# A change to a kernel

A Trainium2 kernel in Tile. Each change is traced through the code before it is run; then its result is given, and at the end why.

## The inputs

From the reference program:

~~~python
D_MODEL = 1024
BATCH = 1
SEQ = 1024
DEPTH = 1
CHUNK = 64
Q_BLOCK = 128
MEM_LEN = 256
EPS = 1e-6
MLA_HEADS = 4
MLA_Q_RANK = 256
MLA_KV_RANK = 128
MLA_NOPE = 64
MLA_ROPE = 32
MLA_V = 128
ROPE_THETA = 10000.0
FOX_HEADS = 4
FOX_DIM = 64
CHK_HEADS = 4
CHK_DIM = 64
CHK_LEFT = 8
BAND = (CHK_LEFT + 1) * CHUNK
REL_MAX = 128
REL_SIZE = (CHUNK - 1) + REL_MAX + 1
A_WIDTH = MLA_HEADS * MLA_V
B_WIDTH = FOX_HEADS * FOX_DIM
C_WIDTH = CHK_HEADS * CHK_DIM
MIX_WIDTH = A_WIDTH + B_WIDTH + C_WIDTH
IN_SIZES = (MLA_Q_RANK, MLA_KV_RANK, MLA_ROPE,
            B_WIDTH, B_WIDTH, B_WIDTH, FOX_HEADS,
            C_WIDTH, C_WIDTH, C_WIDTH)
IN_WIDTH = sum(IN_SIZES)
IN_SPLIT_POINTS = tuple(int(v) for v in np.cumsum(IN_SIZES)[:-1])
CROSS_HEADS = 4
CROSS_DIM = 128
CROSS_WIDTH = CROSS_HEADS * CROSS_DIM
FFN_HIDDEN = ((-(-(8 * D_MODEL) // 3) + 255) // 256) * 256
DEPTH_2 = 2
N_A = DEPTH_2 // 2
N_B = DEPTH_2 - N_A
EXPAND = 2
A_WIDTH_2 = EXPAND * D_MODEL
def setup_inputs(seed=0):
    out = dict(first_inputs(seed))
    for name, value in second_inputs(seed + 1).items():
        if name != "x":
            out[name + "_2"] = value
    return out
def setup_inputs(seed=0):
    import zlib
    import numpy as np
    out = dict(_drawn_inputs(seed))
    spreads = {}
    factors = {'norm_cross': 8.0,
     'norm_mem': 8.0,
     'norm_g_2': 4.283,
     'ada_b_2': 3.867,
     'a_scale_2': 3.146,
     'kv_norm_g_2': 8.0,
     'kv_ada_b_2': 8.0,
     'b_sinks_2': 50.548,
     'rel_bias_2': 3.385}
    for name, (base, spread) in spreads.items():
        noise = np.random.default_rng([zlib.crc32(name.encode()), seed]).standard_normal(out[name].shape)
        drawn = base * np.exp(spread * noise) if base else spread * noise
        out[name] = jnp.asarray(drawn.astype(out[name].dtype))
    for name, factor in factors.items():
        out[name] = (out[name] * factor).astype(out[name].dtype)
    return out
~~~

## The kernel

This version passes the check below. Parts that the changes do not touch are left out, as marked.

~~~python
from contextlib import ExitStack, contextmanager, nullcontext
import concourse.bass as bass
import concourse.tile as tile
from concourse import mybir
from concourse._compat import with_exitstack
F32 = mybir.dt.float32
F32R = mybir.dt.float32r
BF16 = mybir.dt.bfloat16
AF = mybir.ActivationFunctionType
ALU = mybir.AluOpType
AX = mybir.AxisListType
PSUM = bass.MemoryType.PSUM
DRAM = bass.MemoryType.DRAM
S = 1024
HW = 512
# ... lines 16 to 29 left out
def run(*gens):
    for g in gens:
        for _ in g:
            pass
def chain(*gens):
    for g in gens:
        yield from g
def weave(main, fill=None, rate=0.0, bg=(), every=1, lower=nullcontext):
    credit, n = 0.0, 0
    bg = list(bg)
# ... lines 40 to 61 left out
def take(g, n):
    for _ in range(n):
        t = next(g, DONE)
        if t is DONE:
            return
        yield t
def mix(main, bg, every=1):
    for n, t in enumerate(main, 1):
# ... lines 70 to 75 stand in the diff
    V, A, G, T = nc.vector, nc.scalar, nc.gpsimd, nc.tensor
    cst = ctx.enter_context(tc.tile_pool(name="cst", bufs=1))
    tmpp = ctx.enter_context(tc.tile_pool(name="tmpp", bufs=3))
    smp = ctx.enter_context(tc.tile_pool(name="smp", bufs=23))
    wp = ctx.enter_context(tc.tile_pool(name="wp", bufs=3))
    dr = ctx.enter_context(tc.tile_pool(name="dr", bufs=1, space=DRAM))
# ... lines 82 to 87 left out
    def on(name, priority=0):
# ... lines 89 to 92 left out
    def tmp(name="tmp"):
        tmps[0] += 1
        second = tmps[0] % 5 in (1, 3) if lane[0] is None else lane[0] == "fill"
        return tmpp.tile([128, 528], F32, tag="tmp2" if second else "tmp", name=name, bufs=2 if second else 3)
    def mmtile(name="mm"):
        return ps_mm.tile([128, HW], F32, tag="mm", name=name)
    turn = [0]
    def wide(name="wd"):
        turn[0] += 1
        return sctile(name) if turn[0] % 5 else mmtile(name)
    def optile(name="op"):
        return ps_op.tile([128, HW], F32, tag="op", name=name)
    def sctile(name="sc"):
        return ps_sc.tile([128, HW], F32, tag="sc", name=name)
    def tptile(name="tp"):
        return ps_tp.tile([128, HW], F32, tag="tp", name=name)
    def small(w=8, name="sm"):
        if lane[0] == "fill":
            return smp.tile([128, 8], F32, tag="sm2", name=name, bufs=8)[:, :w]
# ... lines 112 to 144 stand in the diff
                (G if pool_split[0] else V).tensor_tensor(out=wl[:, sl], in0=raw[:, sl], in1=wh[:, sl].bitcast(F32),
                                                          op=ALU.subtract)
            wtile[key] = (wh, wl)
            wpos[1] += 1
            load_w(wpos[1] + 2)
    def getw(key):
# ... lines 151 to 157 stand in the diff
        for c in range(2):
            plan(("in_v", b, c), I["w_in_v"][b, c])
    plan("ukv", I["w_ukv"], 768)
    plan("uq", I["w_uq"])
# ... lines 162 to 167 left out
    for f in range(2):
        plan(("o_c", f), I["w_o_c"][f])
    for f in range(4):
        plan(("cq", f), I["w_cq"][f])
# ... lines 172 to 192 stand in the diff
        for s in range(2):
            for e in range(2 if (g, s) == (3, 1) else 1):
                plan(("z", g * 4 + s * 2, e), I["a_w_in"][16 + g * 4 + s * 2])
                plan(("z", g * 4 + s * 2 + 1, e), I["a_w_in"][16 + g * 4 + s * 2 + 1])
# ... lines 197 to 212 left out
    def split(h, l, src):
        A.activation(out=h, in_=src, func=AF.Copy)
        V.tensor_tensor(out=l, in0=src, in1=h.bitcast(F32), op=ALU.subtract)
    def gcopy(out, src):
        G.tensor_scalar(out=out, in0=src.bitcast(F32), scalar1=1.0, scalar2=1.0, op0=ALU.mult, op1=ALU.mult)
# ... lines 218 to 227 left out
    def mm3(ps, wh, wl, xh, xl, start, stop):
        ins = T.matmul(ps, lhsT=wh, rhs=xh, start=start, stop=False)
        for p in list(pins):
            p[0] -= 1
            if p[0] < 0:
                pins.remove(p)
                tc.add_manual_dep(ins.ins, p[1].name, mybir.DependencyInfo(
                    mybir.DependencyClass.NoSync, mybir.DependencyReason.DATA), reason="pin")
        T.matmul(ps, lhsT=wl, rhs=xh, start=False, stop=False)
        T.matmul(ps, lhsT=wh, rhs=xl, start=False, stop=stop)
# ... lines 238 to 240 left out
    ident = cst.tile([128, 128], F32, name="ident")
# ... lines 242 to 246 left out
    ada = cst.tile([128, 64], F32, name="ada")
# ... lines 248 to 251 left out
        def __init__(self, n, width=HW, eng=None, scale=None):
            self.n, self.width, self.eng, self.acc = n, width, eng or V, None
            self.scale = scale
        def add(self, a, i=0):
            kw = {} if self.scale is None else {"scale": self.scale(i)}
            if self.acc is None:
                self.acc = tmpp.tile([128, HW], F32, tag="acc", name="acc", bufs=3)[:, :self.width]
# ... lines 259 to 280 left out
        V.tensor_scalar(out=v, in0=ss, scalar1=1.0 / n, scalar2=eps, op0=ALU.mult, op1=ALU.add)
# ... lines 282 to 284 left out
        G.tensor_tensor(out=r, in0=v, in1=half[:, :v.shape[-1]], op=ALU.pow)
# ... lines 286 to 288 left out
        ps = (mmtile if lane[0] == "fill" else tptile)("spr")[:, :w]
# ... lines 290 to 295 left out
        A.activation(out=o, in_=ps, func=AF.Copy)
# ... lines 297 to 299 left out
        (eng or V).tensor_tensor(out=xn, in0=a, in1=r, op=ALU.mult)
# ... lines 301 to 306 left out
    def g_apply(aps, r, gains, X, shifts=None, k0=0):
        for i, a in enumerate(aps):
            apply_norm(a, r, gains(i), X[0][:, k0 + i, :], X[1][:, k0 + i, :], None if shifts is None else shifts(i))
            yield 0.0
    def order(nf, tail=2):
# ... lines 312 to 316 left out
    def g_dense(wsel, seq, kt, X, evac, ps_of=None, k0=0, first=None):
        first = first or (lambda f: wsel(f)[0])
        for f, hf in seq:
            key, off = wsel(f)
            wh, wl = getw(key)
            ps = (ps_of or wide)()
            Xh, Xl = X[hf]
            for k in range(kt):
                sl = slice(off + k * 128, off + (k + 1) * 128)
                mm3(ps, wh[:, sl], wl[:, sl], Xh[:, k0 + k, :], Xl[:, k0 + k, :], k == 0, k == kt - 1)
                if k == kt - 1:
                    evac(f, hf, ps)
                if k == min(1, kt - 1):
                    ahead(first(f))
                yield 0.65
# ... lines 332 to 334 left out
    d_v = dr.tile([8, 128, 512], F32, name="d_v")
    d_bc = dr.tile([4, 128, 384], F32, name="d_bc")
    d_bs = dr.tile([16, 128, 384], F32, name="d_bs")
# ... lines 338 to 343 stand in the diff
    maskb = afix.tile([128, 3, 128], BF16, name="maskb")
    chunkm = afix.tile([128, 128], F32, name="chunkm")
    yap = yast.enter_context(tc.tile_pool(name="yap", bufs=1, side="right"))
    ya = yap.tile([128, 4, S], F32, name="ya")
    keep = keepst.enter_context(tc.tile_pool(name="keep", bufs=1))
    def keep4(name, dt, rows=128):
# ... lines 350 to 360 left out
    X = [(xp.tile([128, 8, HW], F32R, name=f"xih{hf}"), xp.tile([128, 8, HW], F32R, name=f"xil{hf}"))
# ... lines 362 to 383 left out
        V.tensor_tensor(out=rope[0:64, hs(hf)], in0=rope[0:64, hs(hf)], in1=rx[0:64, hs(hf)], op=ALU.mult)
# ... lines 385 to 401 left out
        for hf in range(2):
# ... lines 403 to 419 left out
        mk = pool.tile([128, 3, 128], F32, name="mk")
        nc.sync.dma_start(out=mk, in_=I["k_masks"])
        oh = pool.tile([96, 2, 384], F32, name="oh")
# ... lines 423 to 428 left out
        A.activation(out=ta[0:4], in_=lf, func=AF.Abs)
        yield 0.0
        V.tensor_copy(out=maskb, in_=mk)
        V.tensor_copy(out=chunkm, in_=mk[:, 1, :])
        A.activation(out=ta[0:4], in_=ta[0:4], func=AF.Exp, scale=-1.0)
# ... lines 434 to 437 left out
        A.activation(out=ta[0:4], in_=ta[0:4], func=AF.Ln, bias=one4)
        bv = pool.tile([4, 384], F32, name="bv")
        V.tensor_copy(out=bv, in_=psb[:4, :384])
        V.tensor_scalar(out=bv, in0=bv, scalar1=psb[:4, 0:1], scalar2=None, op0=ALU.subtract)
        nc.sync.dma_start(out=d_bc, in_=bv.rearrange("h (o t) -> h o t", o=1).to_broadcast([4, 128, 384]))
        yield 0.0
        V.scalar_tensor_tensor(out=ta[0:4], in0=lf, scalar=0.0, in1=ta[0:4], op0=ALU.min, op1=ALU.subtract)
        V.tensor_scalar(out=ta[0:4], in0=ta[0:4], scalar1=-1.0, scalar2=None, op0=ALU.mult)
        V.tensor_tensor_scan(out=lf, data0=one4.to_broadcast([4, S]), data1=ta[0:4], initial=0.0, op0=ALU.mult, op1=ALU.add)
# ... lines 447 to 469 left out
    with tc.tile_pool(name="ring", bufs=1) as ring:
# ... lines 471 to 489 left out
        run(weave(g_dense(inw, [(3, 0), (3, 1)], 8, X, evac_in), bg=[gm], every=2))
    seq = [(f, hf) for f in range(4, 12) for hf in range(2)]
    with tc.tile_pool(name="aset", bufs=1) as aset:
# ... lines 493 to 500 left out
        for i, (ps, o, bias) in enumerate(segs):
# ... lines 502 to 515 left out
        for i, (ps, o, _) in enumerate(segs):
# ... lines 517 to 522 left out
        V.reciprocal(out=sm[:, 0:1], in_=sm[:, 0:1])
        G.tensor_scalar(out=p[:, :K], in0=p[:, :K], scalar1=sm[:, 0:1], scalar2=1.0, op0=ALU.mult, op1=ALU.mult)
    def g_attend(pool, rows, scores, maxes, exps, norm, items_after, live_max, head=None, ptb=2):
        groups, tpend, ppend, pmax, pexp = [], None, None, None, None
        r, u, live = 0, 0, 0
# ... lines 528 to 597 left out
        tiles, bg = {}, [None, None]
# ... lines 599 to 636 left out
        A.activation(out=t[a, :w], in_=ps[b, :w], func=AF.Copy)
        V.tensor_tensor(out=dst, in0=ps[a, :w], in1=t[a, :w], op=ALU.add)
    yb, yc = ya[:, 0:2, :], ya[:, 2:4, :]
    with tc.tile_pool(name="at", bufs=1, side="right") as at:
# ... lines 641 to 766 left out
                    t[seq[i]] = tmpp.tile([128, HW], F32, tag="acc", name="xt", bufs=3)
                    nc.sync.dma_start(out=t[seq[i]], in_=src[:, f, hs(hf)])
            load(0)
            def evac(f, hf, ps):
                load(seq.index((f, hf)) + 1)
                x_ = t.pop((f, hf))
                V.tensor_tensor(out=x_, in0=x_, in1=ps, op=ALU.add)
                nc.sync.dma_start(out=dst[:, f, hs(hf)], in_=x_)
# ... lines 775 to 815 left out
        def scores64(ps, h, qs, ks, more=()):
# ... lines 817 to 888 left out
        def g_fill():
# ... lines 890 to 894 left out
            Y = ysplit()
# ... lines 896 to 901 left out
            Y = ysplit()
# ... lines 903 to 913 left out
        Y = ysplit()
        gy = g_ynorm(yc, 2, 6, Y)
        run(weave(fill, bg=[gy], every=2))
# ... lines 917 to 936 stand in the diff
            self.gate, self.raw = gate, raw
        def __call__(self, f, hf, ps):
            if self.gate is None:
# ... lines 940 to 948 left out
        A.activation(out=X[hf][0][:, f, :], in_=xt(f, hf), func=AF.Copy, scale=gains(f))
        V.scalar_tensor_tensor(out=X[hf][1][:, f, :], in0=xt(f, hf), scalar=gains(f),
                               in1=X[hf][0][:, f, :].bitcast(F32), op0=ALU.mult, op1=ALU.subtract)
    def g_raw_split(hf, gains, X):
        for f in range(8):
            raw_split(f, hf, gains, X)
            yield 0.0
    def g_norm(nm, hf, gains, X, shifts=None):
        r = nm.rstd()
        yield 0.0
        yield from g_apply([xt(k, hf) for k in range(8)], r, gains, X, shifts)
    seqA, seqB = [(f, 0) for f in range(8)], [(f, 1) for f in range(8)]
    owc = lambda f: (("o_c", f // 4), (f % 4) * 256)
    X = [Xtile(), Xtile()]
    gn = lambda i: vc("norm_cross", i)
    res, rq = Residual(eng=G, raw=lambda f, hf: raw_split(f, hf, gn, X)), []
    oc0 = lambda f: ("o_c", 0)
    run(g_dense(owc, seqA, 2, Y, res, wide, first=oc0))
    slack[:] = P_QA
    rq.append(res.nm[0].rstd())
    run(g_dense(owc, seqB, 2, Y, res, wide, first=oc0))
# ... lines 970 to 972 left out
    with tc.tile_pool(name="cr", bufs=1) as cr:
# ... lines 974 to 1024 left out
            def norm(row, st):
                pt, sm = st
                V.reciprocal(out=sm, in_=sm)
                for e in range(2):
                    G.tensor_scalar(out=pt[:, e, :], in0=pt[:, e, :], scalar1=sm[:, e:e + 1], scalar2=1.0,
                                    op0=ALU.mult, op1=ALU.mult)
# ... lines 1031 to 1054 left out
        run(g_dense(cqw, [(0, 0), (1, 0), (0, 1), (1, 1)], 8, X, evac_q, first=lambda f: ("cq", 0)))
# ... lines 1056 to 1064 left out
        res = Residual()
        coA = g_dense(cow[0], seqA, 4, Xo, res, mmtile)
        run(weave(g_cross_half(1, Xo[1]), coA, 0.75))
        run(coA)
# ... lines 1069 to 1084 stand in the diff
            yield 0.0
            yield 0.0
            psb = tptile("psb")
            T.matmul(psb[:16, :384], lhsT=oh[0:32, 384:400], rhs=oh[0:32, 0:384], start=True, stop=True)
            yield 1.0
            bv = mk[0:16, 0:384]
# ... lines 1091 to 1103 stand in the diff
            for k in range(8):
                raw = raws.pop(k)
                if k == 0:
                    tc.keep_in_program_order(
                        V.tensor_scalar(out=acc, in0=raw, scalar1=cact[:, 0:1], scalar2=None, op0=ALU.mult))
                else:
                    V.scalar_tensor_tensor(out=acc, in0=raw, scalar=cact[:, k:k + 1], in1=acc,
# ... lines 1111 to 1175 stand in the diff
            V.scalar_tensor_tensor(out=ada[:, so:so + 8], in0=ada[:, so:so + 8], scalar=1.0, in1=vc(gname, gi, 8),
                                   op0=ALU.add, op1=ALU.mult)
        sums = [(Norm(1024), Norm(1024, eng=G, scale=lambda i: vc("final_norm", i))) for _ in range(2)]
        gg = smp.tile([128, 8], F32, tag="gg", name="gg", bufs=1)
        V.tensor_tensor(out=gg, in0=vc("final_norm", 0, 8), in1=ada[:, 8:16], op=ALU.mult)
        def add_sums(f, hf, ps):
# ... lines 1182 to 1184 left out
        def g_two_norms(hf, Xo, x5):
            slack[:] = P_TB if hf else P_TA
            v = [mean(nm.total(), 1024, e) for nm, e in zip(sums[hf], (EPS, 0.0))]
            V.scalar_tensor_tensor(out=v[1], in0=v[0], scalar=EPS, in1=v[1], op0=ALU.mult, op1=ALU.add)
            r2 = spread(power(v[1]))
            x5.append(power(v[0]))
            yield 0.0
            yield from g_apply([xt(k, hf) for k in range(8)], r2, lambda i: gg[:, i:i + 1], Xo,
                               lambda i: ada[:, i:i + 1])
        def g_x5(hf, x5):
            r1 = spread(x5[hf])
            yield 0.0
            for k in range(8):
# ... lines 1198 to 1207 stand in the diff
        Ph = pl.tile([128, 4, S], F32R, name="Ph")
        Pl = pl.tile([128, 4, S], F32R, name="Pl")
        carry = pl.tile([128, 4, 16], F32, name="carry")
        def evac_u(win, f, hf, ps):
            u = tmp("u")
            if hf == 0:
                V.memset(u[:, 0:16], 0.0)
            else:
                V.tensor_copy(out=u[:, 0:16], in_=carry[:, f, :])
            A.activation(out=u[:, 16:528], in_=ps, func=AF.Copy)
            if hf == 0:
                V.tensor_copy(out=carry[:, f, :], in_=u[:, 512:528])
            src, step, lo = u, 1, 17 - win
            while step < win:
                d = tmp("pd")
                lo += step
                V.tensor_tensor(out=d[:, lo - 1:528], in0=src[:, lo - 1:528], in1=src[:, lo - 1 - step:528 - step],
                                op=ALU.add)
                src = d
                step *= 2
            if hf == 0:
                V.tensor_tensor(out=src[:, 16:16 + win], in0=src[:, 16:16 + win], in1=cnt[:, 0:win], op=ALU.mult)
                V.tensor_scalar(out=src[:, 16:16 + win], in0=src[:, 16:16 + win], scalar1=float(win), scalar2=None,
                                op0=ALU.mult)
            V.scalar_tensor_tensor(out=u[:, 16:528], in0=src[:, 16:528], scalar=1.0 / win, in1=u[:, 16:528],
                                   op0=ALU.mult, op1=ALU.subtract)
            split(Ph[:, f, hs(hf)], Pl[:, f, hs(hf)], u[:, 16:528])
# ... lines 1235 to 1262 left out
        gate = Residual(norm=False, gate=lambda f: ada[:, 16 + f:17 + f])
# ... lines 1264 to 1273 left out
        for g in range(4):
# ... lines 1275 to 1278 left out
            gu = g_dense(lambda f: (("u", g * 4 + f), 0), useq, 8, X, lambda f, hf, ps: evac_u(win, f, hf, ps), wide,
                         first=(lambda f: ("u", 0 if f < 2 else f)) if g == 0 else None)
# ... lines 1281 to 1284 left out
            for s in range(2):
                last = (g, s) == (3, 1)
                Y = [pl.tile([128, 2, 2, HW], F32R, tag=f"Y{e}", name="Y") for e in "hl"]
                for e, halves in enumerate(((0,), (1,)) if last else ((0, 1),)):
# ... lines 1289 to 1291 left out
                    gz = g_dense(lambda f: (("z", g * 4 + s * 2 + f, e), 0), zseq, 8, X, evac_z, wide)
                    gy = chain(g_group(g, s, e, halves, Y),
                               g_aout(g, s, e, [(f, hf) for hf in halves for f in range(8)], Y, rg if last else gate))
# ... lines 1295 to 1301 stand in the diff
    pool_split[0] = True
    kv = ctx.enter_context(tc.tile_pool(name="kv", bufs=1))
    k1 = [kv.tile([128, S], F32R, name=f"k1{i}") for i in range(2)]
# ... lines 1305 to 1311 left out
        A.activation(out=k1[0][0:64, hs(hf)], in_=ps[0:64], func=AF.Copy)
        A.activation(out=k1[1][64:128, hs(hf)], in_=ps[64:128], func=AF.Copy)
        V.tensor_tensor(out=k2[0][0:64, hs(hf)], in0=ps[0:64], in1=k1[0][0:64, hs(hf)].bitcast(F32), op=ALU.subtract)
        V.tensor_tensor(out=k2[1][64:128, hs(hf)], in0=ps[64:128], in1=k1[1][64:128, hs(hf)].bitcast(F32), op=ALU.subtract)
# ... lines 1316 to 1320 left out
        A.activation(out=vt[hf], in_=ps, func=AF.Copy)
    def v_tokens(hf):
        tp = tptile("vtp")
# ... lines 1324 to 1326 left out
        t4 = slice(4 * hf, 4 * hf + 4)
        src = tp.rearrange("p (t h d) -> p t h d", t=4, h=2)
        A.activation(out=vv[:, t4, :, 0:64], in_=src, func=AF.Copy)
        V.tensor_tensor(out=vv[:, t4, :, 64:128], in0=src, in1=vv[:, t4, :, 0:64].bitcast(F32), op=ALU.subtract)
    r[1] = rg.nm[1].rstd()
    kw = lambda f: ("kv_k", 0)
    vw = lambda f: ("kv_v", 0)
# ... lines 1334 to 1340 stand in the diff
        hl = lambda t: (slice(64, 128), slice(0, 64)) if t >= 4 else (slice(0, 64), slice(64, 128))
        def evac_sq(t, hf, ps):
            hi, lo = hl(t)
# ... lines 1344 to 1351 left out
            zs_[t, hf] = tmpp.tile([128, HW], F32, tag="acc", name="zs", bufs=3)
# ... lines 1353 to 1357 left out
        def g_q(t, hf, first=None):
# ... lines 1359 to 1426 left out
            def get():
                if b % 2 == 0:
                    opt["o"] = optile("ops")
                return opt["o"]
# ... lines 1431 to 1452 left out
        gate = Residual(norm=False, gate=lambda f: ada[:, 40 + f:41 + f])
# ... lines 1454 to 1486 left out
                    next(stream)
                bst_load(t + 1)
        stream = g_stream()
# ... lines 1490 to 1496 stand in the diff
        run(g_q(0, 1), g_z(0, 1))
        run(weave(g_attend(sw, [(t, b) for t in range(8) for b in range(8)], s_scores, s_max, s_exp, s_norm, s_items, 4,
                           s_head),
                  stream, 2.0))
        run(stream)
        gate = Residual(gate=lambda f: ada[:, 40 + f:41 + f])
# ... lines 1503 to 1505 left out
        def g_fin(hf):
# ... lines 1507 to 1509 left out
            for k in range(8):
                t = tmp("fo")[:, :HW]
                V.scalar_tensor_tensor(out=t, in0=xt(k, hf), scalar=vc("final_g_2", k), in1=r, op0=ALU.mult, op1=ALU.mult)
                nc.sync.dma_start(out=out[:, k, hs(hf)], in_=t)
                yield 0.0
# ... lines 1515 to 1522 stand in the diff
    f32 = np.float32
    r = {}
    def ft(w, kt=None):
        K, F = w.shape
        return w.reshape(K // 128, 128, F // 128, 128).transpose(2, 1, 0, 3).reshape(F // 128, 128, K)
    def rows(w):
        return w.reshape(-1, 128, w.shape[1])
# ... lines 1530 to 1549 left out
    def several(w, n):
        return w.reshape(-1, n, 128, w.shape[2]).transpose(0, 2, 1, 3).reshape(-1, 128, n * w.shape[2])
    r["w_o_a"] = several(wo[:, :, 0:512], 2)
    r["w_o_b"] = several(wo[:, :, 512:768], 4)
    r["w_o_c"] = several(wo[:, :, 768:1024], 4)
    r["w_cq"] = ft(a["w_cq"][0])
# ... lines 1556 to 1562 stand in the diff
    gw = a["a_w_group_2"][0].reshape(4, 4, 128, 2, 2, 128)
    r["a_w_group"] = gw.transpose(0, 3, 2, 4, 1, 5).reshape(8, 128, 1024)
    r["a_w_out"] = rows(a["a_w_out_2"][0])
    r["w_kv_k"] = ft(a["w_kv_2"][:, :128])[0]
# ... lines 1567 to 1572 left out
    for n, (o, wd) in VCOLS.items():
# ... lines 1574 to 1592 left out
    oh = (np.arange(192)[:, None] == idx[None, :])
# ... lines 1594 to 1604 left out
def kernel(**inputs):
# ... lines 1606 to 1610 left out
    for name, a in _layout(inputs).items():
        arrays[f"in_{name}"] = a
        aps[name] = nc.dram_tensor(f"in_{name}", a.shape, F32, kind="ExternalInput").ap()
# ... lines 1614 to 1616 left out
    res = _run(nc, [arrays], core_ids=[0]).results[0]["out_0"]
    return _np.ascontiguousarray(res.transpose(2, 1, 0).reshape(1, S, 1024))
~~~

## The check

Each version is built for the chip and then run in the instruction-level simulator with its race detector on. The run must end, and the outputs must be finite and agree with the reference within bounds. A version can fail by a data race, a semaphore race, a deadlock, NaN or inf, wrong values, a read of memory that it has not written, or a refusal by the build. The simulator fills memory that was never written with NaN and refuses most reads of bytes that still belong to an earlier tile. Tile gives a tile its slot at its first write; tiles of one tag take their slots in the order in which the code first writes them, while other ready work may be reordered; a deadlock over slots is found when the kernel is built. The race detector takes semaphore waits and drains, with what follows from them, as order. Queue order serves between TensorE's matmuls and transposes, except in the row-tile case below; on another engine it does not order a compute instruction's write after an earlier compute instruction's read, whatever the distance. It also counts as data races, when nothing orders them, two engines on one PSUM bank and 32-partition quadrant, reads included; two matmuls from different row tiles of one tiling mode into one bank and quadrant; and two Pool instructions in which different Q7 cores both read or both write the same 16 partitions, the cores being counted from each operand's start partition. A wait on an engine's compute instruction covers its earlier compute instructions. Most reads of SBUF or PSUM bytes last written under another tensor's name are refused, padding included.

## Change 1, to the kernel above

~~~diff
--- before.py
+++ after.py
@@ -70,6 +70,11 @@
         yield t
         if n % every == 0:
             next(bg, None)
+class Tiles:
+    def __init__(self, tiles):
+        self.t = tiles
+    def __getitem__(self, i):
+        return self.t[i[1]][:, i[2]]
 @with_exitstack
 def tile_net(ctx: ExitStack, tc: tile.TileContext, I: dict, out: bass.AP):
     nc = tc.nc
@@ -112,33 +117,92 @@
         return smp.tile([128, 8], F32, tag="sm", name=name)[:, :w]
     def hs(hf):
         return slice(hf * HW, (hf + 1) * HW)
-    wlist, widx, wraw, wtile = [], {}, {}, {}
-    wpos = [0, 0]
-    wown = {}
-    def plan(key, src, n=1024, own=None):
+    wlist, widx, wraw, wtile, wring = [], {}, {}, {}, []
+    wpos, ring_n, sums = [0, 0], [0, 0], {}
+    rawpool = [None]
+    def plan(key, src, n=1024):
         widx[key] = len(wlist)
-        wlist.append((key, src, n, own))
+        wlist.append((key, src, n, None))
+        ring_n[0] += 1
+        ring_n[1] = 0
+        wring.append(ring_n[0])
+    def plan_fast(name, srcs, n):
+        seq = [(0, "A11")]
+        for i in range(len(srcs)):
+            seq += [(i, o) for o in ("A12", "S2", "S1", "S3")]
+            if i + 1 < len(srcs):
+                seq.append((i + 1, "A11"))
+            seq += [(i, "A22"), (i, "S4")]
+        for i, o in seq:
+            widx[name, i, o] = len(wlist)
+            wlist.append(((name, i, o), srcs[i], n, o))
+            if ring_n[1] == 0:
+                ring_n[0] += 1
+            ring_n[1] = (ring_n[1] + 1) % 2
+            wring.append(ring_n[0])
     def pieces(key):
         return 2 if key in (("in", 0), ("in", 1), ("in", 2)) else 1
+    def load_fast(name, i):
+        if (name, i) in wraw or (name, i, "A11") not in widx:
+            return
+        _, src, n, _ = wlist[widx[name, i, "A11"]]
+        raws = []
+        for e in range(2):
+            raws.append(wp.tile([128, 1024], F32, tag="wraw", name="wraw", bufs=2) if e == 0 else
+                        rawpool[0].tile([128, 1024], F32, tag="sraw", name="sraw", bufs=2))
+            nc.sync.dma_start(out=raws[e][:, :2 * n], in_=src[e])
+        wraw[name, i] = raws
     def load_w(upto):
         while wpos[0] < min(upto, len(wlist)):
-            key, src, n, _ = wlist[wpos[0]]
-            raw = wp.tile([128, 1024], F32, tag="wraw", name="wraw", bufs=2)
-            for i in range(0, n, n // pieces(key)):
-                nc.sync.dma_start(out=raw[:, i:i + n // pieces(key)], in_=src[:, i:i + n // pieces(key)])
-            wraw[key] = raw
+            key, src, n, op = wlist[wpos[0]]
+            if op is not None:
+                if rawpool[0] is None:
+                    return
+                load_fast(*key[:2])
+            else:
+                raw = wp.tile([128, 1024], F32, tag="wraw", name="wraw", bufs=2)
+                for i in range(0, n, n // pieces(key)):
+                    nc.sync.dma_start(out=raw[:, i:i + n // pieces(key)], in_=src[:, i:i + n // pieces(key)])
+                wraw[key] = raw
             wpos[0] += 1
-    pool_split = [False]
+    pool_split, half_tile = [False], [None]
+    def fast_operand(key, n):
+        name, i, o = key
+        r = wraw[name, i]
+        blk = {"A11": r[0][:, :n], "A12": r[0][:, n:2 * n], "A21": r[1][:, :n], "A22": r[1][:, n:2 * n]}
+        def made(what):
+            if (name, i, what) not in sums:
+                a, op, b = {"S1": ("A21", ALU.add, "A22"), "S2": ("S1", ALU.subtract, "A11"),
+                            "S3": ("A11", ALU.subtract, "A21"), "S4": ("A12", ALU.subtract, "S2")}[what]
+                a, b = [made(x) if x in ("S1", "S2") else blk[x] for x in (a, b)]
+                t = rawpool[0].tile([128, HW], F32, tag="ws", name="ws", bufs=4)[:, :n]
+                V.tensor_tensor(out=t, in0=a, in1=b, op=op)
+                sums[name, i, what] = t
+            return sums[name, i, what]
+        return blk[o] if o in blk else made(o)
     def split_w(upto):
         while wpos[1] < min(upto, len(wlist)):
+            key, src, n, op = wlist[wpos[1]]
+            if op is not None and rawpool[0] is None:
+                return
             load_w(wpos[1] + 2)
-            key, src, n, own = wlist[wpos[1]]
+            first = wpos[1] == 0 or wring[wpos[1]] != wring[wpos[1] - 1]
+            if first:
+                half_tile[0] = [wp.tile([128, 1024], F32R, tag=t, name=t) for t in ("wh", "wl")]
+            wh, wl = half_tile[0]
+            if op is not None:
+                o = 0 if first else 512
+                raw = fast_operand(key, n)
+                wh, wl = wh[:, o:o + n], wl[:, o:o + n]
+                A.activation(out=wh, in_=raw, func=AF.Copy)
+                V.tensor_tensor(out=wl, in0=raw, in1=wh.bitcast(F32), op=ALU.subtract)
+                wtile[key] = (wh, wl)
+                wpos[1] += 1
+                if op == "A12":
+                    load_fast(key[0], key[1] + 1)
+                load_w(wpos[1] + 2)
+                continue
             raw = wraw.pop(key)
-            if own is not None:
-                wh, wl = wown[own](), wown[own]()
-            else:
-                wh = wp.tile([128, 1024], F32R, tag="wh", name="wh")
-                wl = wp.tile([128, 1024], F32R, tag="wl", name="wl")
             for i in range(0, n, n // pieces(key)):
                 sl = slice(i, i + n // pieces(key))
                 A.activation(out=wh[:, sl], in_=raw[:, sl], func=AF.Copy)
@@ -151,7 +215,10 @@
         split_w(widx[key] + 1)
         return wtile[key]
     def ahead(key):
-        split_w(widx[key] + 3)
+        i = widx[key]
+        while i < len(wlist) and wring[i] <= wring[widx[key]] + 2:
+            i += 1
+        split_w(i)
     for f in range(12):
         plan(("in", f), I["w_in_f"][f])
     for b in range(2):
@@ -172,21 +239,14 @@
     for e in range(2):
         for f in range(4):
             plan(("co", f, e), I["w_co"][f])
-    NCH = 11
-    def plan_down(c):
-        for jj in range(2):
-            plan(("down", 2 * c + jj), I["w_down"][2 * c + jj])
-    for c in range(NCH):
-        for jj in range(2):
-            j = 2 * c + jj
-            plan(("gate", j), I["w_gu"][j])
-            plan(("up", j), I["w_gu"][22 + j])
-            if j == 20:
-                plan(("down", 18), I["w_down"][18], own="ff")
-        if 1 <= c < NCH - 1:
-            plan_down(c - 1)
-    for j in range(19, 22):
-        plan(("down", j), I["w_down"][j], own="ff" if j < 21 else None)
+    plan(("gate", 0), I["w_gu"][0])
+    plan(("up", 0), I["w_gu"][22])
+    plan_fast("gu", [(I["w_gu"][j], I["w_gu"][22 + j]) for j in range(1, 22)], 512)
+    for c in range(3):
+        plan_fast(f"dn{c}", [(I["w_down_s"][c, f], I["w_down_s"][c, f + 1]) for f in range(0, 8, 2)], 384)
+    for e in range(2):
+        for f in range(4):
+            plan(("dt", f, e), I["w_down_t"][f])
     for g in range(4):
         for f in range(4):
             plan(("u", g * 4 + f), I["a_w_in"][g * 4 + f])
@@ -338,6 +398,9 @@
     d_o = dr.tile([8, 128, S], F32, name="d_o")
     d_x = dr.tile([128, 8, S], F32, name="d_x")
     d_y1 = dr.tile([128, 8, S], F32, name="d_y1")
+    d_h = dr.tile([9, 7, 128, HW], F32, name="d_h")
+    d_ht = dr.tile([4, 2, 128, HW], F32, name="d_ht")
+    NV = 20
     fixst, yast, keepst, xist = [ExitStack() for _ in range(4)]
     afix = fixst.enter_context(tc.tile_pool(name="afix", bufs=1, side="right"))
     bct = afix.tile([128, 4, 256], F32, name="bct")
@@ -917,20 +980,17 @@
         run(gy)
     yast.close()
     fixst.close()
-    xst, xres = ExitStack(), ExitStack()
-    Xp = xst.enter_context(tc.tile_pool(name="Xp", bufs=1, side="right"))
-    xpool = xres.enter_context(tc.tile_pool(name="xpool", bufs=1, side="right"))
-    x = xpool.tile([128, 8, S], F32, name="x")
-    for hf in range(2):
-        for q in range(4):
-            nc.sync.dma_start(out=x[:, 2 * q:2 * q + 2, hs(hf)], in_=d_x[:, 2 * q:2 * q + 2, hs(hf)])
-    slot = [0]
-    def Xtile(i=None):
-        if i is None:
-            i, slot[0] = slot[0] % 2, slot[0] + 1
-        return tuple(Xp.tile([128, 8, HW], F32R, tag=f"X{e}{i}", name=f"X{e}") for e in "hl")
+    ust = ExitStack()
+    up = ust.enter_context(tc.tile_pool(name="up", bufs=1, side="right"))
+    def utile(name, dt=F32R):
+        return up.tile([128, HW], dt, tag="u", name=name, bufs=48)
+    xs = {(k, hf): utile("x", F32) for hf in range(2) for k in range(8)}
+    for (k, hf), t in xs.items():
+        nc.sync.dma_start(out=t, in_=d_x[:, k, hs(hf)])
+    def Xtile():
+        return tuple(Tiles([utile(f"X{e}") for _ in range(8)]) for e in "hl")
     def xt(k, hf):
-        return x[:, k, hs(hf)]
+        return xs[k, hf]
     class Residual:
         def __init__(self, norm=True, gate=None, eng=None, raw=None):
             self.nm = [Norm(1024, eng=eng), Norm(1024, eng=eng)] if norm else None
@@ -1069,16 +1129,24 @@
         X = [Xtile(), None]
         gf = lambda i: vc("norm_ffn", i)
         slack[:] = P_FA
+        def spill(f, hf):
+            nc.sync.dma_start(out=d_x[:, f, hs(hf)], in_=xt(f, hf))
+        for f in range(8):
+            spill(f, 0)
+        res.raw = spill
         rf = [res.nm[0].rstd(), None]
         run(weave(g_dense(cow[1], seqB, 4, Xo, res), bg=[g_raw_split(0, gf, X)], every=4))
         X[1] = Xtile()
         slack[:] = P_FB
         rf[1] = res.nm[1].rstd()
-    with tc.tile_pool(name="ff", bufs=2) as ff:
-        cact = ff.tile([128, 8], F32, name="cact", bufs=1)
+    with tc.tile_pool(name="ff", bufs=1) as ff:
+        rawpool[0] = ff
+        def vtile2(name, dt=F32):
+            return ff.tile([128, HW], dt, tag="v", name=name, bufs=NV)
+        cact = ff.tile([128, 8], F32, name="cact")
         A.activation(out=cact, in_=vc("c_2", 0, 8), func=AF.Silu)
         def g_sliding_bias():
-            oh, mk = [ff.tile([128, 1024], F32, tag="wide", name=n, bufs=6) for n in ("ohs", "mks")]
+            oh, mk = vtile2("ohs"), vtile2("mks")
             nc.sync.dma_start(out=oh[0:32, 0:384], in_=I["k_ohs"])
             nc.sync.dma_start(out=oh[0:32, 384:400], in_=I["rel_bias_2"])
             nc.sync.dma_start(out=mk[0:16, 0:384], in_=I["k_mks"])
@@ -1091,13 +1159,13 @@
             V.tensor_tensor(out=bv, in0=psb[:16, :384], in1=bv, op=ALU.add)
             nc.sync.dma_start(out=d_bs, in_=bv.rearrange("h (o t) -> h o t", o=1).to_broadcast([16, 128, 384]))
             yield 0.0
-        def g_modulation(ch):
-            acc = ff.tile([128, 1024], F32, tag="wide", name="aacc", bufs=6)
+        def g_modulation(ch, h):
+            acc = vtile2("aacc")
             raws = {}
             def load(k):
                 if k < 8:
-                    raws[k] = ff.tile([128, 1024], F32, tag="wide", name="araw", bufs=6)
-                    nc.sync.dma_start(out=raws[k], in_=I["ada_w"][ch, k])
+                    raws[k] = vtile2("araw")
+                    nc.sync.dma_start(out=raws[k], in_=I["ada_w"][ch, k, :, h * HW:(h + 1) * HW])
             load(0)
             load(1)
             yield 0.0
@@ -1111,65 +1179,212 @@
                                            op0=ALU.mult, op1=ALU.add)
                 load(k + 2)
                 yield 0.0
-            for h in range(2):
-                tp = tptile("adt")
-                for j in range(4):
-                    T.transpose(tp[:, j * 128:(j + 1) * 128], acc[:, (4 * h + j) * 128:(4 * h + j + 1) * 128], ident)
-                yield 0.4
-                V.tensor_reduce(out=ada[:, ch * 8 + h * 4:ch * 8 + h * 4 + 4],
-                                in_=tp.rearrange("p (a b) -> p a b", a=4), op=ALU.add, axis=AX.X)
+            tp = tptile("adt")
+            for j in range(4):
+                T.transpose(tp[:, j * 128:(j + 1) * 128], acc[:, j * 128:(j + 1) * 128], ident)
+            yield 0.4
+            V.tensor_reduce(out=ada[:, ch * 8 + h * 4:ch * 8 + h * 4 + 4],
+                            in_=tp.rearrange("p (a b) -> p a b", a=4), op=ALU.add, axis=AX.X)
+            yield 0.0
+        RIGHT = {"A11": "B11", "S2": "T2", "S3": "T3", "A22": "T4", "A12": "B21", "S1": "T1", "S4": "B22"}
+        def right_sums(b, eng):
+            b["T1"], b["T2"] = vtile2("T1"), vtile2("T2")
+            eng.tensor_tensor(out=b["T1"], in0=b["B12"], in1=b["B11"], op=ALU.subtract)
+            eng.tensor_tensor(out=b["T2"], in0=b["B22"], in1=b["T1"], op=ALU.subtract)
+            eng.tensor_tensor(out=b["B12"], in0=b["B22"], in1=b["B12"], op=ALU.subtract)
+            b["T3"] = b.pop("B12")
+        def g_fast(name, npair, nk, R, evac, done=None):
+            bank = {}
+            def product(i, o):
+                wh, wl = getw((name, i, o))
+                if o == "A11":
+                    bank[i, "X"] = sctile("fx")
+                elif o == "A12":
+                    bank[i, "Y"] = mmtile("fy") if i % 2 else optile("fy")
+                elif o == "S1":
+                    bank[i, "Z"] = sctile("fz")
+                b = {"A12": "Y", "S1": "Z", "S4": "Z"}.get(o, "X")
+                ps, new = bank[i, b], o in ("A11", "A12", "S1")
+                rh, rl = R[RIGHT[o]]
+                for k in range(nk):
+                    sl = slice(k * 128, (k + 1) * 128)
+                    T.matmul(ps, lhsT=wh[:, sl], rhs=rh[k], start=new and k == 0, stop=False, skip_group_check=not new)
+                    T.matmul(ps, lhsT=wl[:, sl], rhs=rh[k], start=False, stop=False, skip_group_check=not new)
+                    T.matmul(ps, lhsT=wh[:, sl], rhs=rl[k], start=False, stop=k == nk - 1, skip_group_check=not new)
+                    if k == 0:
+                        ahead((name, i, o))
+                evac(i, o, ps)
+                if o in ("A12", "A22", "S4"):
+                    del bank[i, b]
+                if done is not None:
+                    done(i, o)
+                return 0.65 * nk
+            yield product(0, "A11")
+            for i in range(npair):
+                for o in ("A12", "S2", "S1", "S3"):
+                    yield product(i, o)
+                if i + 1 < npair:
+                    yield product(i + 1, "A11")
+                for o in ("A22", "S4"):
+                    yield product(i, o)
+        def g_gu0(H):
+            sg = {}
+            def evac_g(f, hf, ps):
+                sg[hf] = tmp("sg")[:, :HW]
+                V.tensor_tensor(out=sg[hf], in0=ps, in1=rf[hf], op=ALU.mult)
+                A.activation(out=sg[hf], in_=sg[hf], func=AF.Silu)
+            def evac_u(f, hf, ps):
+                H[hf] = vtile2("H")
+                V.tensor_tensor(out=sg[hf], in0=sg[hf], in1=ps, op=ALU.mult)
+                V.tensor_tensor(out=H[hf], in0=sg[hf], in1=rf[hf], op=ALU.mult)
+            for hf in range(2):
+                yield from g_dense(lambda f: (("gate", 0), 0), [(0, hf)], 8, X, evac_g, wide, first=lambda f: ("gate", 0))
+                yield from g_dense(lambda f: (("up", 0), 0), [(0, hf)], 8, X, evac_u, wide, first=lambda f: ("gate", 0))
+        R = {}
+        def put(o, k, src):
+            h, l = [vtile2("R", F32R) if o == "B21" or (o, e) == ("B22", 1) else utile("R") for e in range(2)]
+            R.setdefault(o, ([], []))
+            R[o][0].append(h)
+            R[o][1].append(l)
+            split(h, l, src)
+        def norm(k, hf):
+            V.scalar_tensor_tensor(out=xt(k, hf), in0=xt(k, hf), scalar=gf(k), in1=rf[hf], op0=ALU.mult, op1=ALU.mult)
+        bs = [{"B11": xt(k, 0), "B21": xt(k + 4, 0), "B12": xt(k, 1), "B22": xt(k + 4, 1)} for k in range(4)]
+        def g_operands0():
+            for k in range(8):
+                norm(k, 0)
+                if k >= 4:
+                    put("B21", k, xt(k, 0))
                 yield 0.0
-        def g_gu(c, H):
-            for jj in range(2):
-                j = 2 * c + jj
-                sg = {}
-                def evac_g(f, hf, ps):
-                    sg[hf] = tmp("sg")[:, :HW]
-                    if j == 0:
-                        V.tensor_tensor(out=sg[hf], in0=ps, in1=rf[hf], op=ALU.mult)
-                    A.activation(out=sg[hf], in_=sg[hf] if j == 0 else ps, func=AF.Silu)
-                def evac_u(f, hf, ps):
-                    V.tensor_tensor(out=sg[hf], in0=sg[hf], in1=ps, op=ALU.mult)
-                    if j == 0:
-                        V.tensor_tensor(out=sg[hf], in0=sg[hf], in1=rf[hf], op=ALU.mult)
-                    split(H[0][:, jj, hf, :], H[1][:, jj, hf, :], sg[hf])
-                for part in ((((0, 0),), ((0, 1),)) if c == 0 else (((0, 0), (0, 1)),)):
-                    yield from g_dense(lambda f: (("gate", j), 0), part, 8, X, evac_g, wide, first=lambda f: ("gate", j))
-                    yield from g_dense(lambda f: (("up", j), 0), part, 8, X, evac_u, wide,
-                                       first=lambda f: ("gate" if c == 0 else "up", j))
-        wown["ff"] = lambda: ff.tile([128, 1024], F32R, tag="wide", name="wown", bufs=6)
-        def g_down(c, seq, evac, n=1):
-            w = [getw(("down", 2 * c + j)) for j in range(2 * n)]
-            for f, hf in seq:
-                sl = slice(f * 128, (f + 1) * 128)
-                ps = wide()
-                for j in range(2 * n):
-                    H = Hs[c + j // 2]
-                    mm3(ps, w[j][0][:, sl], w[j][1][:, sl], H[0][:, j % 2, hf, :], H[1][:, j % 2, hf, :],
-                        j == 0, j == 2 * n - 1)
-                evac(f, hf, ps)
-                ahead(("down", 2 * c + (0 if n == 1 else 2 * n - 1)))
-                yield 1.3 * n
-        def Htile():
-            return (ff.tile([128, 2, 2, HW], F32R, tag="Hh", name="Hh"), ff.tile([128, 2, 2, HW], F32R, tag="Hl", name="Hl"))
+        def g_operands1():
+            for k in range(4):
+                put("B11", k, xt(k, 0))
+                yield 0.0
+            for k in range(4):
+                norm(k, 1)
+                norm(k + 4, 1)
+                yield 0.0
+                right_sums(bs[k], G)
+                put("T2", k, bs[k]["T2"])
+                yield 0.0
+        def g_operands2():
+            for o in ("T1", "T3", "T4", "B22"):
+                for k in range(4):
+                    if o == "T4":
+                        G.tensor_tensor(out=bs[k]["B21"], in0=bs[k]["B21"], in1=bs[k]["T2"], op=ALU.subtract)
+                    put(o, k, bs[k]["B21" if o == "T4" else o])
+                    yield 0.0
+        BLK = ("B11", "B21", "T2", "T1", "T3", "T4", "B22")
+        hold, Hlast = {}, {}
+        def hidden(j, H):
+            hold[j] = H
+            if j >= 18:
+                for hf in range(2):
+                    nc.sync.dma_start(out=d_ht[j - 18, hf], in_=H[hf])
+            elif j % 2:
+                a, b = hold.pop(j - 1), hold.pop(j)
+                blk = {"B11": a[0], "B12": a[1], "B21": b[0], "B22": b[1]}
+                for n in ("B11", "B21", "B22"):
+                    nc.sync.dma_start(out=d_h[j // 2, BLK.index(n)], in_=blk[n])
+                t4 = vtile2("T4")
+                right_sums(blk, G)
+                G.tensor_tensor(out=t4, in0=blk["B21"], in1=blk["T2"], op=ALU.subtract)
+                blk["T4"] = t4
+                for n in ("T1", "T2", "T3", "T4"):
+                    nc.sync.dma_start(out=d_h[j // 2, BLK.index(n)], in_=blk[n])
+        ev = {}
+        def evac_gu(i, o, ps):
+            if o in ("A11", "S2", "S3"):
+                ev[i, o] = t = tmp("ev")[:, :HW]
+                A.activation(out=t, in_=ps, func=AF.Copy)
+                if o == "S3":
+                    ev[i, "C22"] = c = tmp("c22")[:, :HW]
+                    V.tensor_tensor(out=c, in0=ev.pop((i, "Z")), in1=ev.pop((i, "S3")), op=ALU.add)
+            elif o == "S1":
+                ev[i, "Z"] = ps
+            elif o in ("A12", "S4"):
+                c = ev[i, "g0" if o == "A12" else "g1"] = vtile2("H")
+                V.tensor_tensor(out=c, in0=ps, in1=ev.pop((i, "A11" if o == "A12" else "S2")), op=ALU.add)
+                A.activation(out=c, in_=c, func=AF.Silu)
+                if o == "S4":
+                    G.tensor_tensor(out=c, in0=c, in1=ev.pop((i, "C22")), op=ALU.mult)
+                    hidden(i + 1, [ev.pop((i, "g0")), ev.pop((i, "g1"))])
+            else:
+                V.tensor_tensor(out=ev[i, "g0"], in0=ev[i, "g0"], in1=ps, op=ALU.mult)
+        mods = chain(g_sliding_bias(), *[g_modulation(ch, h) for ch in range(8) for h in range(2)])
+        H0 = [None, None]
+        run(g_raw_split(1, gf, X))
+        gu0 = g_gu0(H0)
+        for g in (g_operands0(), g_operands1()):
+            run(weave(take(gu0, 16), bg=[g]))
+        run(gu0)
+        hidden(0, H0)
+        run(g_operands2())
+        run(mix(g_fast("gu", 21, 4, R, evac_gu), mods, 1))
+        run(mods)
+        R.clear()
+        for k, hf in xs:
+            xs[k, hf] = utile("x", F32)
+            nc.sync.dma_start(out=xs[k, hf], in_=d_x[:, k, hs(hf)])
         add = Residual(norm=False)
-        mods = chain(g_sliding_bias(), *[g_modulation(ch) for ch in range(8)])
-        Hs = []
-        for c in range(NCH):
-            Hs.append(Htile())
-            if c == 0:
-                gu = g_gu(c, Hs[c])
-                run(g_raw_split(1, gf, X))
-                run(take(gu, 16))
-                for hf in range(2):
-                    gr = g_apply([xt(k, hf) for k in range(8)], rf[hf], gf, X[hf])
-                    run(weave(take(gu, 16), bg=[gr], every=2))
-                run(gu)
-            else:
-                run(mix(g_gu(c, Hs[c]), mods, 5))
-            if 1 <= c < NCH - 1:
-                run(mix(g_down(c - 1, seqA + seqB, add), mods, 3))
-        run(mods)
+        NSL = 3
+        stage = {}
+        def fetch(c, o):
+            stage[c, o] = []
+            for q in range(NSL):
+                t = vtile2("hr")
+                nc.sync.dma_start(out=t, in_=d_h[c * NSL + q, BLK.index(o)])
+                stage[c, o].append(t)
+        def place(c, o, Rc):
+            Rc[o] = ([], [])
+            for t in stage.pop((c, o)):
+                h, l = [vtile2("R", F32R) if o in ("T1", "B22") else utile("R") for _ in range(2)]
+                split(h, l, t)
+                Rc[o][0].append(h)
+                Rc[o][1].append(l)
+        def evac_dn(i, o, ps):
+            f = 2 * i
+            for k, hf in {"A11": ((f, 0),), "A12": ((f, 0),), "S2": ((f, 1),), "S4": ((f, 1),), "S1": (),
+                          "S3": ((f + 1, 1),), "A22": ((f + 1, 0),)}[o]:
+                V.tensor_tensor(out=xt(k, hf), in0=xt(k, hf), in1=ps, op=ALU.add)
+            if o == "S1":
+                V.tensor_tensor(out=xt(f + 1, 1), in0=xt(f + 1, 1), in1=ps, op=ALU.add)
+        ORD = [RIGHT[o] for o in ("A11", "A12", "S2", "S1", "S3", "A22", "S4")]
+        Rs = [{} for _ in range(3)]
+        fetch(0, ORD[0])
+        fetch(0, ORD[1])
+        for n, b in enumerate(ORD):
+            place(0, b, Rs[0])
+            if n + 2 < 7:
+                fetch(0, ORD[n + 2])
+        Ht = [None, None]
+        def fetch_tail(n):
+            t = vtile2("hr")
+            nc.sync.dma_start(out=t, in_=d_ht[n % 4, n // 4])
+            stage["t", n] = t
+        def place_tail(n):
+            h, l = utile("Ht"), utile("Ht")
+            split(h, l, stage.pop(("t", n)))
+            if Ht[n // 4] is None:
+                Ht[n // 4] = (Tiles([]), Tiles([]))
+            Ht[n // 4][0].t.append(h)
+            Ht[n // 4][1].t.append(l)
+        for c in range(3):
+            def done(i, o, c=c):
+                n = ORD.index(RIGHT[o])
+                if i < 3:
+                    if c < 2 and (i, o) in ((2, "S2"), (2, "S3")):
+                        fetch(c + 1, ORD[0 if o == "S2" else 1])
+                    return
+                if c < 2:
+                    place(c + 1, ORD[n], Rs[c + 1])
+                    if n + 2 < 7:
+                        fetch(c + 1, ORD[n + 2])
+                elif n < 4:
+                    for m in (2 * n, 2 * n + 1):
+                        fetch_tail(m)
+                        place_tail(m)
+            run(g_fast(f"dn{c}", 4, NSL, Rs[c], evac_dn, done))
         V.tensor_tensor(out=ada[:, 0:48], in0=ada[:, 0:48], in1=vc("ada_b_2", 0, 48), op=ALU.add)
         V.tensor_tensor(out=ada[:, 48:64], in0=ada[:, 48:64], in1=vc("kv_ada_b_2", 0, 16), op=ALU.add)
         for (so, gname, gi) in ((8, "norm_g_2", 0), (32, "norm_g_2", 8), (56, "kv_norm_g_2", 0)):
@@ -1198,10 +1413,12 @@
                 V.scalar_tensor_tensor(out=xt(k, hf), in0=xt(k, hf), scalar=vc("final_norm", k), in1=r1,
                                        op0=ALU.mult, op1=ALU.mult)
                 yield 0.0
-        run(g_down(9, seqA, add_sums, 2))
+        tail = [lambda f, e=e: (("dt", f // 2, e), (f % 2) * 512) for e in range(2)]
+        run(g_dense(tail[0], seqA, 4, Ht, add_sums))
         X, x5 = [Xtile(), None], []
-        run(weave(g_down(9, seqB, add_sums, 2), bg=[g_two_norms(0, X[0], x5)]))
+        run(weave(g_dense(tail[1], seqB, 4, Ht, add_sums), bg=[g_two_norms(0, X[0], x5)], every=2))
         X[1] = Xtile()
+        rawpool[0] = None
     with tc.tile_pool(name="pl", bufs=1) as pl:
         cnt = pl.tile([128, 16], F32, name="cnt")
         nc.sync.dma_start(out=cnt, in_=I["k_cnt"])
@@ -1295,7 +1512,7 @@
                     if last and e == 1:
                         r = [rg.nm[0].rstd(), None]
                         run(gz)
-                        XA, XL = Xtile(0), Xtile(1)
+                        XA, XL = Xtile(), Xtile()
                         run(weave(gy, bg=[g_two_inputs(0, r, ((XA, 56, 48), (XL, 32, 24)))]))
                     else:
                         run(gz, gy)
@@ -1334,7 +1551,7 @@
     kw0 = lambda f: "kv_k"
     X = [XA, None]
     run(g_dense(kw, [(0, 0)], 8, X, evac_k, first=kw0), g_dense(vw, [(0, 0)], 8, X, evac_v, first=kw0))
-    XB = Xtile(0)
+    XB = Xtile()
     X = [XL, XB]
     with tc.tile_pool(name="sw", bufs=1) as sw:
         qs_, zs_ = {}, {}
@@ -1490,7 +1707,7 @@
         bst_load(0)
         run(weave(g_q(0, 0, "kv_k"), bg=[g_two_inputs(1, r, ((XB, 56, 48),))]))
         run(g_dense(kw, [(0, 1)], 8, X, evac_k, first=kw0), g_dense(vw, [(0, 1)], 8, X, evac_v, first=kw0))
-        X[1] = XB = Xtile(0)
+        X[1] = XB = Xtile()
         run(weave(g_z(0, 0), bg=[g_two_inputs(1, r, ((XB, 32, 24),))]))
         v_tokens(0)
         v_tokens(1)
@@ -1515,8 +1732,7 @@
         run(g_out(0))
         run(mix(g_out(1), g_fin(0), 4))
         run(g_fin(1))
-    xres.close()
-    xst.close()
+    ust.close()
 def _layout(inp):
     import numpy as np
     a = {k: np.asarray(v) for k, v in inp.items()}
@@ -1556,7 +1772,10 @@
     r["w_ckv"] = ft(a["w_ckv"][0])
     r["w_co"] = several(ft(a["w_co"][0]), 2)
     r["w_gu"] = ft(a["w_gu"][0])
-    r["w_down"] = rows(a["w_down"][0])
+    wd = ft(a["w_down"][0]).reshape(8, 128, 22, 128)
+    r["w_down_s"] = np.stack([np.concatenate([wd[:, :, 6 * c + e:6 * c + 6:2] for e in range(2)], axis=2)
+                              for c in range(3)]).reshape(3, 8, 128, 768)
+    r["w_down_t"] = several(wd[:, :, 18:].reshape(8, 128, 512), 2)
     aw = np.concatenate([a["ada_w_2"][0], a["ada_w_2"][1], a["kv_ada_w_2"]], axis=1)
     r["ada_w"] = aw.reshape(8, 128, 8, 1024).transpose(2, 0, 1, 3)
     r["a_w_in"] = ft(a["a_w_in_2"][0])
~~~

### Trace

1. The hunks in order.
- Class `Tiles`: indexes a list of 2-D tiles as `[:, k, cols]`.
- Weight planner: `plan_fast`, `load_fast`, `fast_operand`, `wring`, shared `half_tile`. Tags `wraw` (2), `sraw` (2), `ws` (4), `wh`/`wl` (3).
- `ahead`: goes by ring number instead of index+3.
- Plan: gate/up 0, fast `gu` (21 pairs, n=512), fast `dn0..2` (4 pairs, n=384), tail `dt`.
- DRAM `d_h`, `d_ht`; `NV = 20`.
- `x` and `Xp` become tag `u`, 48 tiles of 2 KiB; `Xtile` loses its index.
- FFN: x is spilled to `d_x`, then a seven-product scheme for gate/up and down; tag `v` (20); modulation in halves; PSUM banks X, Y, Z.
- Tail dense, later `Xtile()` calls, `ust.close()`, host layouts `w_down_s`, `w_down_t`.

2. Algebra. S1=A21+A22, S2=S1-A11, S3=A11-A21, S4=A12-S2. T1=B12-B11, T2=B22-T1, T3=B22-B12, and the code's T4 is B21-T2. Bank X receives A11·B11, +S2·T2, +S3·T3, +A22·T4. Since T4 has its sign reversed, the last sum is C21 = U3 + A22(B21-T2), which is right. C11 = P1+P2, C12 = U2+(P5+P3), C22 = U3+P5. `evac_gu` uses exactly these: copies after A11, S2, S3; Z is read at S3, before S4 adds to it. Gate is row 1 and up row 2, so g0 is silu(C11)·C21 and g1 is silu(C12)·C22. `evac_dn` adds X after A11 and Y to (f,0), X after S2 and Z after S4 to (f,1), X after S3 and Z after S1 to (f+1,1), X after A22 to (f+1,0). Closed.

3. Do the PSUM bits survive a bank resumed after a read? `start=new and k == 0` is true only for A11, A12 and S1. The Trainium skill's PSUM page says a matmul without the first flag adds where the bit is set, that engine reads do not change bits, and a synchronised read mid-group is allowed. X and Z are separate one-bank tiles, so no other start clears them. Order of `sctile` writes: X0, Z0, X1 (before A22(0) and S4(0)), Z1. Three are live at X1; at Z1, X0 and Z0 are finished. The `sc` buffer count is in omitted lines; three slots suffice, and `turn[0] % 5` giving four of five tiles to it is consistent with more than two. Vector adds read one PSUM operand each: at S3 it is Z plus an SBUF copy. Pool touches only SBUF tiles, such as `c`, `C22` and the H tiles.

4. `tmp` slots. Per pair: S2=n, S3=n+1, c22=n+2, next A11=n+3. Live together: S2,S3,c22, then S2,c22,A11. With n%5=1, S2 and c22 take both `tmp2` slots and A11 (4) takes `tmp`. No set exceeds two in `tmp2` or three in `tmp`; S4(i) releases S2 and c22 before S2(i+1) is written.

5. Weight ring. `gu` has 7·21=147 entries, `dn` 3·28=84, total 231, odd. The last ring has only its first half written, and only that half is read; `plan` resets `ring_n[1]`. The 147th shares a tile with dn0's first: columns 0:512 and 512:896, disjoint. `ahead` in ring r fills up to r+2, reusing r-1, whose products are all traced. Plan order equals product order A11(0), A12,S2,S1,S3,A11(1),A22,S4.
Raw slots: raw i+1 is fetched at A12(i), after S4(i-1) was made, so two slots suffice. At S4(3) of dn2, dt0 takes the free `wraw`; dt1 is loaded after S4's sum is made. `ws`: S1, S2, S3, S4 have at most three live. With `rawpool[0]` None both loops return, so fast entries wait for `ff`. For the last pair `load_fast(name, 4)` finds no index and returns.

6. Is `sums` damaged when later rebound to a list of `Norm` pairs? The closure shares that cell. But every fast entry is obtained by `getw` before the dn loops end, and the remaining entries have op None. Closed.

7. Tag `u`. xs 16 + X 32 = 48. `g_operands0` writes only `v` for B21. After the first 16 yields of gu0, X[0]'s 16 tiles are finished; `g_operands1` needs B11 8 + T2 8 = 16. After gu0, X[1] frees 16: T1 8 + T3 8. T4 needs 8: xs(0..3,0) gave 4, xs(0..3,1) gave 4 after the T3 splits. B22 highs need 4: xs(4..7,0) gave 4 after T4. That is exactly 48 with the four B22 sources. It fits.
Down: 30 + xs 16 = 46. `place(c+1, ORD[n])` runs after the i=3 product of that operand, its last read; 6 tiles against 2+6. Tail: 4 tiles at each of n=0..3, against 8, 10, 12, 8 free. Then xs 16, Ht 16, X[0] 16 = 48. Later XA, XL, XB replace tiles whose dense calls were already run.

8. Tag `v`. gu0: B21 8, H0 2, T1/T2 8 = 18. In `gu`: B21 8 + B22 lows 4 = 12 persistent. At odd j, T1's first write has a0,a1,b0,b1,T1 = 5, beside modulation's acc and two raws = 3: total 20 of 20. T2's write comes when a0 is done; t4's when b1 is done. Does anything add one more? `load(k + 2)` follows the read of raw k, so modulation never exceeds three, and `hidden` has no yield inside. It fits exactly. Down: 12 + 6 staged = 18; at T1's replacement 6 (B22) + 6 staged + 6 new = 18.

9. Values. `norm` scales xs in place; this destroys x, so is it saved? `spill` stores half 0 after coA has ended, and `res.raw = spill` serves half 1. The call inside `Residual` is omitted; the earlier use `raw_split` needed the updated x at that same hook. `raw_split(1)` is traced before any `norm`. The reload follows through the same names `d_x`. B22 is not changed before its split, and B21 is split before T4 overwrites it.

10. DRAM and layout. j=1..17 odd gives d_h 0..8, j=18..21 gives d_ht 0..3. All seven blocks are stored before a fetch: B11, B21, B22 first, then T1..T4, T3 being a[1]. `w_down_s[c]` takes tiles 6c+e, step 2, matching pair 3c+q; shape 6·128=768=2n. `w_down_t` is [4,128,1024], offset `(f % 2) * 512`, kt=4. Column 399 of `oh` lies inside 512.

11. Space in `ff` before, apart from `cact`: 24576+32768=57344 bytes. After, again apart from `cact`: 40960+8192+8192=57344. `u` is 98304, as x 32768 + X 65536 was. No growth.

12. `mm3` is bypassed by `g_fast`, so a pending pin would attach to a later matmul, still after its target; no cycle follows.

13. Nothing failed. The riskiest new accesses are the v write of T1 in `hidden` at 20 of 20, closed by `load(k + 2)` coming after raw k's read, and the resumed X/Z banks, closed by `start=new and k == 0`. What remains open is in omitted lines (the `sc` count, names such as `xs`). The forecast is a pass.

Verdict before the run: it passes the check (chance of passing: 80 in 100).

### Result

The version passed the check. It also gave the right result on a Trainium2 chip.

## Why change 1 passed

A near version deadlocked:

~~~text
DeadlockException: Deadlock detected!
Tile R_8392 (needed by I-8394, InstTensorTensor from kernel.py::275) is waiting for a slot of tag 'u' of pool 'up' (bufs=48); all of that tag's slots are held by R_8215, R_8216, R_8222, R_8223, R_8229, R_8230, R_8236, R_8237, R_8253, R_8254, R_8273, R_8274, R_8291, R_8292, R_8308, R_8309, R_8327, R_8328, R_8331, R_8332, R_8335, R_8336, R_8339, R_8340, R_8343, R_8344, R_8347, R_8348, R_8351, R_8352, R_8355, R_8356, R_8360, R_8361, R_8365, R_8366, R_8370, R_8371, R_8375, R_8376, R_8379, R_8380, R_8383, R_8384, R_8387, R_8388, R_8391, x_6514.
[cut]
~~~

From that version to this one:

~~~diff
--- before.py
+++ after.py
@@ -1243,5 +1243,5 @@
         R = {}
         def put(o, k, src):
-            h, l = [vtile2("R", F32R) if o == "B21" else utile("R") for _ in range(2)]
+            h, l = [vtile2("R", F32R) if o == "B21" or (o, e) == ("B22", 1) else utile("R") for e in range(2)]
             R.setdefault(o, ([], []))
             R[o][0].append(h)
~~~

The near version ran out of slots in tag `u` while `g_operands2` built the right operands. `utile` gives 48 slots. Before B22 is placed, B11, T2, T1, T3 and T4 hold 5 × 8 = 40, and the four B22 sources `xt(4..7, 1)` hold 4 more. A source is released only after its `split`, whose last instruction reads it.

The near version took both halves of B22 from `u`. Each step adds two tiles and frees one source. At the last step the count is 40 + 6 + 1 source = 47; the high part makes 48, and the low part needs a 49th. The message shows this: 47 `R` tiles and `x_6514` hold every slot, and `R_8392` is needed by I-8394, an InstTensorTensor. That is `split`'s subtract, which must run before the remaining source is free, so it waits on itself. That `x_6514` is that source follows from the code; the message does not say it.

Here `(o, e) == ("B22", 1)` sends the four lows to tag `v`. During `g_operands2`, `u` then peaks at 45, or 48 even if all four highs come before any source is freed. `v` pays four slots: 8 for B21 and 4 lows, then 5 in `hidden` and 3 for the modulation, exactly `NV = 20`. The message fits the rule that a slot is freed only after its tile's last access, here the read by `split`'s subtract.

The trace in hindsight. The forecast was right. Step 7 decided it: it counted `u` block by block and closed B22 with "B22 highs need 4", at most 40 + 4 + 4 = 48. Step 8 counted what the moved lows cost in `v`: 12 + 5 + 3 = 20. The pass settles that both tags fit and that the slot count of `sc`, left open in step 3, is enough. Steps 3 and 9 rested partly on left-out lines, the `sc` count and the hook call inside `Residual`; step 12 on the pins. The chip run, with its right result, also supports the resumed PSUM banks of step 3.

To carry over. When a change splits tiles from a shared tag into high and low parts in that same tag, count the live slots at each split with its source still held, since the low part's write reads that source. If part of a block moves to another tag to make room, recount that tag's own peak too.
